# A change to a kernel

A Trainium2 kernel in Tile for eight cores. Each change is traced through the code before it is run; then its result is given, and at the end why.

## The inputs

From the reference program:

~~~python
D_MODEL = 1024
BATCH = 1
SEQ = 1024
DEPTH = 1
GRID_W = 64
N_HEADS_A = 8
HEAD_DIM = 64
W_ATTN = N_HEADS_A * HEAD_DIM
WIN_H = 8
WIN_W = 16
N_BLOCKS_B = 8
BLOCK_W = 64
W_LRU = N_BLOCKS_B * BLOCK_W
CONV_W = 4
C_LRU = 8.0
SPLITS = (W_ATTN, W_ATTN, W_ATTN, W_ATTN, W_LRU, W_LRU, D_MODEL, D_MODEL)
D_IN = sum(SPLITS)
ALPHA = (2 * DEPTH) ** 0.25
BETA = (8 * DEPTH) ** -0.25
LN_EPS = 1e-5
kernel_name = "hybrid_natten_rglru_deepnorm_encoder"
_drawn_inputs = setup_float32
def setup_float32(seed: int = 0) -> dict:
    key = jax.random.key(0)
    ks = jax.random.split(key, 16)
    f32 = jnp.float32
    D = D_MODEL
    x = jax.random.normal(ks[0], (BATCH, SEQ, D), f32)
    emb_ln_g = 1.0 + 0.01 * jax.random.normal(ks[1], (D,), f32)
    emb_ln_b = 0.01 * jax.random.normal(ks[2], (D,), f32)
    w_in = jax.random.normal(ks[3], (DEPTH, D, D_IN), f32) * D ** -0.5
    rpb = 0.1 * jax.random.normal(ks[4], (DEPTH, N_HEADS_A, 2 * WIN_H - 1, 2 * WIN_W - 1), f32)
    conv_w = jax.random.normal(ks[5], (DEPTH, CONV_W, W_LRU), f32) * CONV_W ** -0.5
    conv_b = 0.01 * jax.random.normal(ks[6], (DEPTH, W_LRU), f32)
    lru_gate_w = jax.random.normal(ks[7], (DEPTH, 2, 2, N_BLOCKS_B, BLOCK_W, BLOCK_W), f32) * BLOCK_W ** -0.5
    lru_gate_b = 0.01 * jax.random.normal(ks[8], (DEPTH, 2, 2, N_BLOCKS_B, BLOCK_W), f32)
    a_c = jax.random.uniform(ks[9], (DEPTH, 2, W_LRU), f32, 0.9, 0.999)
    a_base = a_c ** (1.0 / C_LRU)
    lru_lambda = jnp.log(a_base) - jnp.log1p(-a_base)
    w_branch_attn = jax.random.normal(ks[10], (DEPTH, W_ATTN, D), f32) * (W_ATTN ** -0.5) * BETA
    w_branch_lru = jax.random.normal(ks[11], (DEPTH, W_LRU, D), f32) * (W_LRU ** -0.5) * BETA
    b_merge = 0.01 * jax.random.normal(ks[12], (DEPTH, 2, D), f32)
    w_out = jax.random.normal(ks[13], (DEPTH, D, D), f32) * (D ** -0.5) * BETA
    ln_g = 1.0 + 0.01 * jax.random.normal(ks[14], (DEPTH, D), f32)
    ln_b = 0.01 * jax.random.normal(ks[15], (DEPTH, D), f32)
    return {"x": x, "emb_ln_g": emb_ln_g, "emb_ln_b": emb_ln_b, "w_in": w_in, "rpb": rpb,
            "conv_w": conv_w, "conv_b": conv_b, "lru_gate_w": lru_gate_w, "lru_gate_b": lru_gate_b,
            "lru_lambda": lru_lambda, "w_branch_attn": w_branch_attn, "w_branch_lru": w_branch_lru,
            "b_merge": b_merge, "w_out": w_out, "ln_g": ln_g, "ln_b": ln_b}
def setup_float32(seed=0):
    import zlib
    import numpy as np
    out = dict(_drawn_inputs(seed))
    spreads = {}
    factors = {'emb_ln_g': 5.257,
     'emb_ln_b': 4.091,
     'rpb': 8.0,
     'conv_b': 5.943,
     'lru_gate_b': 64.0,
     'w_branch_attn': 3.997,
     'b_merge': 35.963,
     'ln_g': 33.115,
     'ln_b': 32.956}
    for name, (base, spread) in spreads.items():
        noise = np.random.default_rng([zlib.crc32(name.encode()), seed]).standard_normal(out[name].shape)
        drawn = base * np.exp(spread * noise) if base else spread * noise
        out[name] = __import__('jax').numpy.asarray(drawn.astype(out[name].dtype))
    for name, factor in factors.items():
        out[name] = (out[name] * factor).astype(out[name].dtype)
    return out
def setup_inputs():
    return {k: jnp.asarray(v).astype(jnp.bfloat16) for k, v in setup_float32(0).items()}
~~~

## The kernel

This version passes the check below. Parts that the changes do not touch are left out, as marked.

~~~python
import contextlib
import math
import ml_dtypes
import numpy as np
import concourse.bass as bass
import concourse.tile as tile
from concourse import mybir
from concourse.replica_groups import get_cc_xor_peer_info
F32 = mybir.dt.float32
BF = mybir.dt.bfloat16
ACT = mybir.ActivationFunctionType
OP = mybir.AluOpType
AX = mybir.AxisListType
ALPHA = 2.0 ** 0.25
# ... lines 15 to 17 left out
GROUPS = [list(range(8))]
# ... lines 19 to 29 left out
    rs = np.clip(np.arange(rows) - 4, 0, 8)
    cs = np.clip(np.arange(cols) - 8, 0, 48)
    q = np.zeros((64, rows, cols), np.float32)
    k = np.zeros((64, rows, cols), np.float32)
    for a in range(9):
        q[a] = (rs == a)[:, None]
        kr = np.arange(rows)
        k[a] = np.where((kr >= a) & (kr < a + 8), 0.0, BIG)[:, None]
    for a in range(49):
        q[9 + a] = (cs == a)[None, :]
        kc = np.arange(cols)
        k[9 + a] = np.where((kc >= a) & (kc < a + 16), 0.0, BIG)[None, :]
    q = q.reshape(64, 2, 8, 4, 16)[:, :, ::-1, :, ::-1].transpose(0, 1, 3, 2, 4)
    return np.ascontiguousarray(q.reshape(64, 1024)).astype(ml_dtypes.bfloat16), k.reshape(64, 1024).astype(ml_dtypes.bfloat16)
def _route(arm, r, xor):
    p = get_cc_xor_peer_info(arm.logical, xor)
    return r ^ xor, p.peer_pid, p.peer_routing_id, p.peer_dma_mask
def _split_masks(routes):
    far = [i for i, t in enumerate(routes) if t[3] != 0xFFFF]
    near = [i for i, t in enumerate(routes) if t[3] == 0xFFFF]
    used = 0
    masks = [0] * len(routes)
    for i in far + near:
        n = 0
        for e in range(16):
            if n < 2 and (routes[i][3] >> e) & 1 and not (used >> e) & 1:
                masks[i] |= 1 << e
                used |= 1 << e
                n += 1
        assert n == 2
    return masks
def _ap(t, offset, dims):
    return bass.AP(t, offset, dims)
def kernel(tc, ins, outs):
    nc = tc.nc
    out = outs[0]
    x = ins["x"]
    w_in = ins["w_in"]
    ET = mybir.EngineType
    def hd(a):
        return a.tensor if isinstance(a, bass.AP) else a
    qm_np, km_np = _mask_tables()
    bf = ml_dtypes.bfloat16
    ident_d = nc.inline_tensor(np.eye(128).astype(bf), name="ident_c")
    qm_d = nc.inline_tensor(qm_np, name="qmask_c")
    km_d = nc.inline_tensor(km_np, name="kmask_c")
    sel = np.zeros((128, 2, 128), np.float32)
    sel[4:6, 0] = 1.0
    sel[0:2, 1] = 1.0
    sel_d = nc.inline_tensor(sel.reshape(128, 256).astype(bf), name="sel_c")
    pid = {}
    with contextlib.ExitStack() as es:
        cp = es.enter_context(tc.sbuf_pool(name="const", bufs=1))
        wk = es.enter_context(tc.sbuf_pool(name="work", bufs=2))
        wk4 = es.enter_context(tc.sbuf_pool(name="work4", bufs=4))
        pm = es.enter_context(tc.psum_pool(name="pmm", bufs=4))
# ... lines 86 to 92 stand in the diff
        wr = T("wr", [128, 3, 8, 128])
        BASES = [2560, 2048, 512, 1024, 0, 1536]
        ident2 = T("ident2", [128, 128])
        ident = ident2[:, :]
        vecs = T("vecs", [32, 128])
        selt = T("selt", [128, 2, 128])
        def xload(t0, n):
            nc.sync.dma_start(xall[:, t0:t0 + n, :], x[0, t0 * 128:(t0 + n) * 128, :].rearrange("(i p) f -> p i f", p=128))
        def wslice(j):
            nc.sync.dma_start(wr[:, j // 2, :, 64 * (j % 2):64 * (j % 2) + 64], w_in[0].rearrange("(k p) c -> p k c", p=128)[:, :, bass.ds(pid["sp"] * 64 + BASES[j], 64)])
        xo = T("xo", [128, 1024])
        PAD = 160
        rpad = dp.tile([1, PAD * 2 + 465], BF, name="rpad")
        rph = ins["rpb"][0, 0].rearrange("a b -> (a b)").unsqueeze(0)
        rt = rpad[:, :]
        pid["act"] = nc.scalar.partition_id()
        nc.scalar.dma_start(xo[:], x[0, bass.ds(pid["act"] * 128, 128), :])
        nc.sync.dma_start(ident2[:], ident_d[:, :])
# ... lines 111 to 118 stand in the diff
        for j in range(2, 4):
            wslice(j)
# ... lines 121 to 130 stand in the diff
        epsc = T("epsc", [128, 4], F32)
        for c, val in enumerate((EPS, EPS / (ALPHA * ALPHA), 1e-30, math.log(0.5))):
            nc.vector.memset(epsc[:, c:c + 1], val)
        u2 = T("u2", [128, 1027])
        nc.gpsimd.memset(u2[:, 0:2], 0.0)
        nc.gpsimd.memset(u2[:, 1024:1027], 0.0)
        gw = T("gw", [128, 2, 128])
        nc.gpsimd.memset(gw[:], 0.0)
        bz = T("bz", [128, 8, 2])
        cw = T("cw", [128, 4])
        for d in range(2):
            nc.gpsimd.dma_start(cw[64 * d:64 * d + 64], _ap(hd(ins["conv_w"]), 0, [[1, 64], [64, 4]]), allow_slow_non_contiguous=True)
        lam = T("lam", [128, 1])
        nc.gpsimd.dma_start(lam[:], ins["lru_lambda"][0].rearrange("a c -> (a c)").unsqueeze(1))
        cb = T("cb", [128, 1])
        nc.gpsimd.dma_start(cb[:], _ap(hd(ins["conv_b"]), 0, [[0, 2], [1, 64], [1, 1]]), allow_slow_non_contiguous=True)
        gb = T("gb", [128, 2])
        qT = T("qT", [128, 1024])
        kT = T("kT", [128, 1024])
        def warmup(n):
# ... lines 151 to 162 stand in the diff
            nc.vector.tensor_copy(vT[:], vps[:])
            nc.vector.tensor_scalar(hb[:], vps[:, 16:32], 0.5, None, OP.mult)
        wrow = T("wrow", [6, 3, 128])
# ... lines 166 to 172 stand in the diff
            nc.vector.scalar_tensor_tensor(wcol[:, c, 2:3], ps[:, 0:1], -1.0, wcol[:, c, 0:1], OP.mult, OP.subtract)
            nc.vector.tensor_copy(wcol[:, c, 3:4], ps[:, 1:2])
        def sums_t(c):
            pst = pt.tile([6, 128], BF, name="tr")
            nc.tensor.transpose(pst[:], wcol[:, c, :], ident)
            nc.vector.tensor_copy(wrow[:, c, :], pst[:])
        xT = T("xT", [128, 8, 1024])
        mvs = T("mvs", [128, 2], F32)
        rstd = T("rstd", [128, 1], F32)
        cols = T("cols", [128, 6])
        rowo = T("rowo", [6, 128])
        rows6 = T("rows6", [6, 1024])
        rsb = T("rsb", [128, 1024], F32)
        def stats_a():
            st = wk.tile([128, 2, 6], F32, name="st")
            for c in range(2):
                nc.vector.bn_stats(st[:, c, :], xo[:, c * 512:(c + 1) * 512])
            nc.vector.bn_aggr(mvs[:], st[:].rearrange("p a b -> p (a b)"))
            lv = wk.tile([128, 1], F32, name="lv")
            nc.scalar.activation(lv[:], mvs[:, 1:2], ACT.Ln, bias=epsc[:, 0:1])
            nc.scalar.activation(rstd[:], lv[:], ACT.Exp, scale=-0.5)
            nc.scalar.activation(cols[:, 3:4], lv[:], ACT.Exp, scale=0.5)
            nc.vector.tensor_copy(cols[:, 0:3:2], mvs[:, 0:1].broadcast_to([128, 2]))
            nc.vector.tensor_tensor(cols[:, 1:2], mvs[:, 0:1], cols[:, 0:1], OP.subtract)
# ... lines 197 to 203 stand in the diff
                (recv,) = cc.sems
                for arm in tc.SwitchCoreId([ET.Pool], n=128):
                    r = arm.logical % 8
                    routes = [_route(arm, r, xr) for xr in range(8)]
                    masks = _split_masks(routes)
                    cc.remote_dma_fused([
                        bass.RemoteDMATransfer(dma_engine_mask=m, src=rowo[:],
# ... lines 211 to 236 stand in the diff
            nc.tensor.matmul(ps[:], wrow[:, c, :], rows6[:, HS[hf]], start=False, stop=True)
        zb = T("zb", [64, 1024])
        szb = T("szb", [64, 1024])
# ... lines 240 to 255 stand in the diff
                src = _ap(ps.tensor, ps[64:128, c0:c0 + 1].offset, [pp, [cstep, 2], [64, 8], [1, 32]])
# ... lines 257 to 268 stand in the diff
            nc.scalar.activation(sza[64:128, sl], za[64:128, sl], ACT.Tanh, scale=0.5)
            nc.gpsimd.tensor_tensor(sza[64:128, sl], sza[64:128, sl], za[64:128, sl], OP.mult)
            nc.gpsimd.tensor_tensor(sza[64:128, sl], sza[64:128, sl], za[64:128, sl], OP.add)
        lsm = T("lsm", [128, 6], F32)
        gbh = T("gbh", [128, 2], F32)
        cbf = T("cbf", [128, 1], F32)
        dg = T("dg", [128, 2, 2, 64])
        def lru_consts_act():
            nc.scalar.activation(lsm[:, 0:1], lam[:], ACT.Abs)
            nc.scalar.activation(lsm[:, 1:2], lsm[:, 0:1], ACT.Exp, scale=-1.0)
            nc.scalar.activation(lsm[:, 2:3], lsm[:, 1:2], ACT.Ln, bias=1.0)
        def lru_consts():
            nc.vector.tensor_scalar(lsm[:, 3:4], lam[:], -1.0, 0.0, OP.mult, OP.max)
            nc.vector.tensor_tensor(lsm[:, 3:4], lsm[:, 3:4], lsm[:, 2:3], OP.add)
            nc.vector.tensor_scalar(lsm[:, 4:5], lsm[:, 3:4], -4.0, None, OP.mult)
            nc.vector.tensor_scalar(lsm[:, 5:6], lsm[:, 3:4], 4.0, None, OP.mult)
            nc.vector.tensor_scalar(gbh[:], gb[:], 0.5, None, OP.mult)
            nc.vector.tensor_copy(cbf[:], cb[:])
            for d in range(2):
                bc = [64, 2, 2, 64]
                nc.gpsimd.tensor_tensor(dg[64 * d:64 * d + 64], ident[64 * d:64 * d + 64, 64 * d:64 * d + 64].unsqueeze(1).unsqueeze(1).broadcast_to(bc),
                                        cw[64 * d:64 * d + 64, d:4:2].unsqueeze(2).unsqueeze(3).broadcast_to(bc), OP.mult)
        uc = T("uc", [128, 1024])
        tr_ = T("th_r", [128, 1024], F32)
        ti = T("th_i", [128, 1024], F32)
        la = T("la", [128, 1024], F32)
        lq = T("lq", [128, 1024], F32)
        lm = T("lm", [128, 1024], F32)
        hh = T("hh", [128, 1024])
        hl = T("hl", [128, 1], F32)
        def lru_conv(hf):
            ps = pm.tile([128, 512], F32, name="mm")
            for j in range(2):
                nc.tensor.matmul(ps[:], dg[:, j, :, :].rearrange("p a b -> p (a b)"), u2[:, hf * 512 + 2 * j:hf * 512 + 2 * j + 512], start=(j == 0), stop=(j == 1))
            nc.vector.tensor_scalar(uc[0:64, HS[hf]], ps[0:64, :], cbf[0:64, :], None, OP.add)
            nc.scalar.activation(uc[64:128, HS[1 - hf]], ps[64:128, ::-1], ACT.Identity, bias=cbf[64:128, :])
        def lru_gate(c, g, dst):
            ps = pm.tile([128, 512], F32, name="mm")
            nc.tensor.matmul(ps[:], gw[:, g, :], uc[:, HS[c]], start=True, stop=True)
            nc.scalar.activation(dst[:, HS[c]], ps[:], ACT.Tanh, scale=0.5, bias=gbh[:, g:g + 1])
        def lru_b(c):
            sl = HS[c]
            nc.scalar.activation(la[:, sl], tr_[:, sl], ACT.Exp, scale=lsm[:, 4:5], bias=lsm[:, 4:5])
            nc.scalar.activation(lq[:, sl], tr_[:, sl], ACT.Tanh, scale=lsm[:, 5:6], bias=lsm[:, 5:6])
            nc.gpsimd.tensor_tensor(lm[:, sl], la[:, sl], la[:, sl], OP.mult)
        def lru_i(c):
            sl = HS[c]
            nc.vector.scalar_tensor_tensor(ti[:, sl], ti[:, sl], 1.0, uc[:, sl], OP.add, OP.mult)
        def lru_m(c):
            sl = HS[c]
            nc.vector.scalar_tensor_tensor(lm[:, sl], lm[:, sl], 1.0, lq[:, sl], OP.add, OP.mult)
        def lru_sq(c):
# ... lines 321 to 331 stand in the diff
                nc.vector.tensor_copy(hl[:], hh[:, 511:512])
        yt = T("yt", [128, 1024])
        def lru_y(hf):
            sl = HS[hf]
# ... lines 336 to 342 stand in the diff
        ub = dp.tile([3, 16, 23 * 32], BF, name="ub")
        def late_small_loads():
            q = nc.gpsimd
            for d in range(2):
                q.dma_start(gb[64 * d:64 * d + 64], _ap(hd(ins["lru_gate_b"]), 128 * d, [[1, 64], [64, 2]]), allow_slow_non_contiguous=True)
# ... lines 348 to 354 stand in the diff
            ut = ub[:, :, :]
# ... lines 356 to 375 stand in the diff
            q.dma_start(lngb[:, 0, :], _ap(hd(ins["ln_g"]), 0, [[0, 128], [1, 1024]]))
            q.dma_start(lngb[:, 1, :], _ap(hd(ins["ln_b"]), 0, [[0, 128], [1, 1024]]))
        va = T("va", [128, 4, 4, 64])
        k3 = kT[:, :].rearrange("p (r c) -> p r c", c=64)
        z3 = sza[:, :].rearrange("p (r c) -> p r c", c=64)
        y3 = yt[:, :].rearrange("p (r c) -> p r c", c=64)
        def v_tr():
            vps2 = pt.tile([128, 4, 4, 64], BF, name="tr")
            for rc in range(4):
                for g in range(4):
                    nc.tensor.transpose(vps2[:, rc, g, :], vTt[64:128, g, 4 * rc:4 * rc + 4, :].rearrange("p r c -> p (r c)"), ident[64:128, 64:128])
            nc.vector.tensor_copy(va[:], vps2[:])
        def att_s(R, g):
            ps = pm.tile([128, 384], F32, name="mm")
            qs = slice(R * 512 + g * 128, R * 512 + g * 128 + 128)
            nc.tensor.matmul(ps[:], qT[:, qs], k3[:, 4 * R:4 * R + 12, K0[g]:K0[g] + 32], start=True, stop=False)
            nc.tensor.matmul(ps[:], ident, bias[:, R * 3 + KIND[g], :], start=False, stop=True)
            mx = wk4.tile([128, 1], F32, name="mx")
            nc.vector.tensor_reduce(mx[:], ps[:], AX.X, OP.max, negate=True)
            p = wk4.tile([128, 384], BF, name="p")
            sm = wk4.tile([128, 1], F32, name="sm")
            nc.scalar.activation(p[:], ps[:], ACT.Exp, bias=mx[:], accum_out=sm[:])
            return p, sm
        def att_n(pair):
            p, sm = pair
            rv = wk4.tile([128, 1], F32, name="rv")
# ... lines 402 to 413 stand in the diff
                nc.tensor.matmul(po[64:128, g, :], va[:, R + c, g, :], pT[:, c, :], start=(c == 0), stop=(c == 2), tile_position=(0, 64))
# ... lines 415 to 446 stand in the diff
        def gate_act(b4):
# ... lines 448 to 455 stand in the diff
            for arm in tc.SwitchCoreId([ET.Pool], n=128):
                r = arm.logical % 8
                routes = [_route(arm, r, xr) for xr in range(8)]
                masks = _split_masks(routes)
                cc.remote_dma_fused([
                    bass.RemoteDMATransfer(dma_engine_mask=m, src=src[p0:p0 + 64, d * 128:(d + 1) * 128],
                                           dst=bass.Dst(dst_t[64 * (r % 2):64 * (r % 2) + 64, r // 2, :], rid=rid, pnc=pnc, write_sem=sem.sem))
                    for (d, pnc, rid, _), m in zip(routes, masks) if d in ranks])
        bps = {}
        def branch_b(hb2):
            pb = pm.tile([128, 4, 128], F32, name="mm")
            for m in range(4):
                mc = hb2 * 4 + m
                for j in range(4):
                    nc.tensor.matmul(pb[:, m, :], wb[:, j, mc * 128:(mc + 1) * 128], ybr[:, j, :], start=(j == 0), stop=(j == 3))
# ... lines 471 to 477 stand in the diff
            pa = pm.tile([128, 4, 128], F32, name="mm")
            for m in range(4):
                mc = hb2 * 4 + m
# ... lines 481 to 598 stand in the diff
        branch_a(0)
        branch_a(1)
        fin = T("fin", [128, 1024])
        st2 = T("st2", [128, 3, 6], F32)
        parts = [(0, 512), (512, 768), (768, 1024)]
        pos = [pm.tile([128, c1 - c0], F32, name="mm") for c0, c1 in parts]
        for kh in range(2):
            for pi, (c0, c1) in enumerate(parts):
                if kh == 0:
                    for kc in range(c0 // 128, c1 // 128):
                        nc.tensor.matmul(pos[pi][:, kc * 128 - c0:kc * 128 - c0 + 128], ho[:, kc, :], ident, start=(kc * 128 == c0), stop=False, skip_group_check=True)
                for k in range(4 * kh, 4 * kh + 4):
                    nc.tensor.matmul(pos[pi][:], mT[:, k, :], wo[:, k, c0:c1], start=False, stop=(k == 7), skip_group_check=True)
        for pi in range(3):
            nc.vector.bn_stats(st2[:, pi, :], pos[pi][:])
        mv2 = T("mv2", [128, 2], F32)
        nc.vector.bn_aggr(mv2[:], st2[:].rearrange("p a b -> p (a b)"))
        rs2 = T("rs2", [128, 1], F32)
        nmr = T("nmr", [128, 1], F32)
        tn = T("tn", [128, 512], F32)
        t1b = T("t1b", [128, 512])
        nc.scalar.activation(rs2[:], mv2[:, 1:2], ACT.Ln, bias=epsc[:, 1:2])
        nc.scalar.activation(rs2[:], rs2[:], ACT.Exp, scale=-0.5)
        nc.vector.scalar_tensor_tensor(tn[:], pos[0][:], mv2[:, 0:1], lngb[:, 0, HS[0]], OP.subtract, OP.mult)
        nc.vector.scalar_tensor_tensor(nmr[:], mv2[:, 0:1], -1.0, rs2[:], OP.mult, OP.mult)
        nc.vector.scalar_tensor_tensor(fin[:, HS[0]], tn[:], rs2[:], lngb[:, 1, HS[0]], OP.mult, OP.add)
        for pi in (1, 2):
            nc.scalar.activation(t1b[:, 256 * (pi - 1):256 * pi], pos[pi][:], ACT.Identity, scale=rs2[:], bias=nmr[:])
        nc.vector.tensor_tensor(t1b[:], t1b[:], lngb[:, 0, HS[1]], OP.mult)
        nc.vector.tensor_tensor(fin[:, HS[1]], t1b[:], lngb[:, 1, HS[1]], OP.add)
        ga = xall
        with tc.collective(replica_groups=GROUPS, shared_outs=[ga[:]], sems=4) as cc:
            for arm in tc.SwitchCoreId([mybir.EngineType.Pool], n=128):
                r = arm.logical % 8
                if r == 0:
                    cc.wait_entry_barrier(synchronizes=[ga[:]])
                    for n in range(2):
                        cc.wait_inc(cc.sems[2 * n], 3 * 16, acquire=[ga[:, 1:4, HS[n]]])
                        cc.wait_inc(cc.sems[2 * n + 1], 4 * 8, acquire=[ga[:, 4:8, HS[n]]])
                else:
                    _, pnc, rid, mask = _route(arm, r, r)
                    for n in range(2):
                        cc.remote_dma(ga[:, r, HS[n]], fin[:, HS[n]], remote_sem=cc.sems[2 * n + (r >= 4)], pid=pnc, routing_id=rid, dma_engine_mask=mask)
        o3 = out[0].rearrange("(r p) f -> p r f", p=128)
        for arm in tc.SwitchCoreId([mybir.EngineType.SP], n=128):
            if arm.logical % 8 == 0:
                for n in range(2):
                    nc.sync.dma_start(o3[:, 0, HS[n]], fin[:, HS[n]])
                    nc.sync.dma_start(o3[:, 1:4, HS[n]], ga[:, 1:4, HS[n]])
                    nc.sync.dma_start(o3[:, 4:8, HS[n]], ga[:, 4:8, HS[n]])
~~~

## The check

Each version is built for the chip and then run in the instruction-level simulator with its race detector on. The run must end, and the outputs must be finite and agree with the reference within bounds. A version can fail by a data race, a semaphore race, a deadlock, NaN or inf, wrong values, a read of memory that it has not written, or a refusal by the build. The simulator fills memory that was never written with NaN and refuses most reads of bytes that still belong to an earlier tile. Tile gives a tile its slot at its first write; tiles of one tag take their slots in the order in which the code first writes them, while other ready work may be reordered; a deadlock over slots is found when the kernel is built.

## Change 1, to the kernel above

~~~diff
--- before.py
+++ after.py
@@ -86,7 +86,7 @@
         pt = es.enter_context(tc.psum_pool(name="ptr", bufs=3))
         pv = es.enter_context(tc.psum_pool(name="ppv", bufs=1))
         dp = es.enter_context(tc.tile_pool(name="dram", bufs=1, space=bass.MemoryType.DRAM))
-        es.enter_context(tc.manual_schedule(engines={ET.PE, ET.Activation, ET.SP}))
+        es.enter_context(tc.manual_schedule(engines={ET.PE, ET.Activation, ET.SP, ET.DVE}))
         def T(name, shape, dt=BF):
             return cp.tile(shape, dt, name=name)
         xall = T("xall", [128, 8, 1024])
@@ -111,8 +111,8 @@
         xload(0, 2)
         nc.sync.dma_start(vecs[0:8, :], ins["emb_ln_g"][:].rearrange("(k p) -> k p", p=128))
         nc.sync.dma_start(vecs[8:16, :], ins["emb_ln_b"][:].rearrange("(k p) -> k p", p=128))
+        nc.sync.dma_start(vecs[16:32, :], ins["b_merge"][0].rearrange("t (k p) -> (t k) p", p=128))
         xload(2, 2)
-        nc.sync.dma_start(vecs[16:32, :], ins["b_merge"][0].rearrange("t (k p) -> (t k) p", p=128))
         pid["sp"] = nc.sync.partition_id()
         for j in range(2):
             wslice(j)
@@ -121,10 +121,10 @@
         nc.sync.dma_start(selt[:], sel_d[:, :].rearrange("p (a b) -> p a b", a=2))
         for t in (4, 6):
             xload(t, 2)
-        nc.sync.dma_start(rpad[:, PAD:PAD + 465], rph)
-        nc.sync.dma_start(_ap(rt.tensor, rt.offset, [[PAD + 465, 2], [1, PAD]]), _ap(rph.tensor, rph.offset, [[0, 2], [1, PAD]]))
         for j in range(4, 6):
             wslice(j)
+        nc.sync.dma_start(rpad[:, PAD:PAD + 465], rph)
+        nc.sync.dma_start(_ap(rt.tensor, rt.offset + 0, [[PAD + 465, 2], [1, PAD]]), _ap(rph.tensor, rph.offset, [[0, 2], [1, PAD]]))
         nc.scalar.preload_act_table_set("natural_log_exp_and_others")
         warm = T("warm", [128, 512])
         nc.vector.memset(warm[:], 0.0)
@@ -151,12 +151,12 @@
             ps = pm.tile([128, 512], F32, name="mm")
             for _ in range(n):
                 nc.tensor.matmul(ps[:], warm[:, 0:128], warm[:], start=True, stop=True)
-        warmup(12)
+        warmup(10)
         vT = T("vT", [128, 32], F32)
         vB = T("vB", [128, 16])
         hb = T("hb", [128, 16], F32)
         def vec_prep():
-            vps = pt.tile([128, 32], BF, name="tr")
+            vps = pm.tile([128, 32], BF, name="mm")
             nc.tensor.transpose(vps[:], vecs[:], ident[0:32, 0:32])
             nc.vector.tensor_copy(vB[:], vps[:, 0:16])
             nc.vector.tensor_copy(bz[:], vps[:, 0:16].rearrange("p (a k) -> p k a", a=2))
@@ -166,7 +166,7 @@
         wcol = T("wcol", [128, 3, 6])
         nc.gpsimd.memset(wcol[:], 0.0)
         def sums(c):
-            ps = pm.tile([128, 2], F32, name="mm")
+            ps = pt.tile([128, 2], F32, name="tr")
             for k in range(8):
                 nc.tensor.matmul(ps[:], wr[:, c, k, :], bz[:, k, :], start=(k == 0), stop=(k == 7))
             nc.vector.tensor_scalar(wcol[:, c, 0:2], ps[:, 0:1].broadcast_to([128, 2]), -1.0, None, OP.mult)
@@ -197,7 +197,9 @@
         def stats_b():
             nc.vector.tensor_copy(cols[:, 4:5], rstd[:])
             nc.vector.tensor_tensor(cols[:, 5:6], rstd[:], cols[:, 4:5], OP.subtract)
-            ps = pt.tile([6, 128], BF, name="tr")
+            nc.vector.scalar_tensor_tensor(mvs[:, 1:2], mvs[:, 0:1], -1.0, rstd[:], OP.mult, OP.mult)
+        def stats_send():
+            ps = pm.tile([6, 128], BF, name="mm")
             nc.tensor.transpose(ps[:], cols[:], ident)
             nc.vector.tensor_copy(rowo[:], ps[:])
             with tc.collective(replica_groups=GROUPS, shared_outs=[rows6[:]], sems=1) as cc:
@@ -211,26 +213,40 @@
                                                dst=bass.Dst(rows6[:, r * 128:(r + 1) * 128], rid=rid, pnc=pnc, write_sem=recv.sem))
                         for (dst, pnc, rid, _), m in zip(routes, masks)])
                 cc.wait_inc(recv, 16, acquire=[rows6[:]])
+        ho = T("ho", [128, 8, 128])
+        xn = T("xn", [128, 1024])
+        def own_norm():
+            nc.vector.tensor_scalar(xn[:], xo[:], rstd[:], mvs[:, 1:2], OP.mult, OP.add)
+        def own_tr():
+            tp = pm.tile([128, 8, 128], BF, name="mm")
+            for k in range(8):
+                nc.tensor.transpose(tp[:, k, :], xn[:, k * 128:(k + 1) * 128], ident)
+            return tp
+        def own_ev(tp, ks):
+            for k in ks:
+                nc.scalar.activation(ho[:, k, :], tp[:, k, :], ACT.Identity, scale=vT[:, k:k + 1], bias=vT[:, 8 + k:9 + k])
         def row_bc(hf):
             pb = pm.tile([128, 512], F32, name="mm")
             nc.tensor.matmul(pb[:], selt[0:6, 0, :], rows6[:, HS[hf]], start=True, stop=True)
             nc.scalar.activation(rsb[:, HS[hf]], pb[:], ACT.Copy)
         HS = [slice(0, 512), slice(512, 1024)]
-        def trans(hf, kk):
-            tr = pt.tile([128, 2, 512], BF, name="tr")
-            for k2 in range(2):
-                for i in range(4):
-                    k = 2 * kk + k2
-                    nc.tensor.transpose(tr[:, k2, i * 128:(i + 1) * 128], xall[:, 4 * hf + i, k * 128:(k + 1) * 128], ident)
+        def tr_tiles():
+            return [pt.tile([128, 2, 512], BF, name="tr") for _ in range(3)] + [pv.tile([128, 2, 512], BF, name="pv")]
+        def tr_mm(trs, hf, kk, pr):
             for k2 in range(2):
                 k = 2 * kk + k2
-                if k2 == 0:
-                    nc.scalar.activation(xT[:, k, HS[hf]], tr[:, k2, :], ACT.Copy, scale=vT[:, k:k + 1])
-                else:
-                    nc.vector.tensor_scalar(xT[:, k, HS[hf]], tr[:, k2, :], vT[:, k:k + 1], None, OP.mult)
-        def proj(hf, c):
-            ps = pm.tile([128, 512], F32, name="mm")
-            for k in range(8):
+                for i in (2 * pr, 2 * pr + 1):
+                    nc.tensor.transpose(trs[kk][:, k2, i * 128:(i + 1) * 128], xall[:, 4 * hf + i, k * 128:(k + 1) * 128], ident)
+        def tr_ev(trs, hf, k, act):
+            tr = trs[k // 2]
+            if act:
+                nc.scalar.activation(xT[:, k, HS[hf]], tr[:, k % 2, :], ACT.Copy, scale=vT[:, k:k + 1])
+            else:
+                nc.vector.tensor_scalar(xT[:, k, HS[hf]], tr[:, k % 2, :], vT[:, k:k + 1], None, OP.mult)
+        def proj(hf, c, ps=None, ks=range(8)):
+            if ps is None:
+                ps = pm.tile([128, 512], F32, name="mm")
+            for k in ks:
                 nc.tensor.matmul(ps[:], wr[:, c, k, :], xT[:, k, HS[hf]], start=(k == 0), stop=False)
             return ps
         def proj_end(ps, hf, c):
@@ -240,16 +256,20 @@
         za = T("za", [128, 1024])
         sza = T("sza", [128, 1024])
         vTt = T("vTt", [128, 4, 16, 32])
-        def ev_u(ps, hf):
+        def ev_u2(ps, hf):
             sl = HS[hf]
             nc.vector.tensor_tensor(u2[0:64, 2 + hf * 512:2 + hf * 512 + 512], ps[64:128, :], rsb[64:128, sl], OP.mult)
             nc.scalar.activation(u2[64:128, 1 + hf * 512:1 + hf * 512 + 512], u2[0:64, 2 + hf * 512:2 + hf * 512 + 512], ACT.Copy)
+        def ev_zb(ps, hf):
+            sl = HS[hf]
             nc.vector.tensor_tensor(zb[:, sl], ps[0:64, :], rsb[0:64, sl], OP.mult)
             nc.scalar.activation(szb[:, sl], zb[:, sl], ACT.Tanh, scale=0.5)
-            nc.vector.scalar_tensor_tensor(szb[:, sl], szb[:, sl], 1.0, zb[:, sl], OP.add, OP.mult)
-        def ev_kv(ps, hf):
+            nc.gpsimd.tensor_tensor(szb[:, sl], szb[:, sl], zb[:, sl], OP.mult)
+            nc.gpsimd.tensor_tensor(szb[:, sl], szb[:, sl], zb[:, sl], OP.add)
+        def ev_k(ps, hf):
             sl = HS[hf]
             nc.vector.scalar_tensor_tensor(kT[0:64, sl], ps[0:64, :], 0.125, rsb[0:64, sl], OP.mult, OP.mult)
+        def ev_v(ps, hf):
             pp = list(ps[64:128, 0:1].ap[0])
             rp = list(rsb[64:128, 0:1].ap[0])
             for g0, gs, c0, cstep in ((0, 3, 0, 32), (1, 1, 8, 16)):
@@ -257,12 +277,14 @@
                 rsv = _ap(rsb.tensor, rsb[64:128, hf * 512 + c0:hf * 512 + c0 + 1].offset, [rp, [cstep, 2], [64, 8], [1, 32]])
                 dst = (vTt[64:128, 0:4:3, :, :] if gs == 3 else vTt[64:128, 1:3, :, :])[:, :, 8 * hf:8 * hf + 8, :]
                 nc.vector.tensor_tensor(dst, src, rsv, OP.mult)
-        def ev_qz(ps, hf):
+        def ev_q(ps, hf):
             sl = HS[hf]
             src = ps[0:64, :].rearrange("p (r g c) -> p r g c", g=4, c=16)[:, ::-1, :, ::-1]
             rsv = rsb[0:64, sl].rearrange("p (r g c) -> p r g c", g=4, c=16)[:, ::-1, :, ::-1]
             dst = qT[0:64, sl].rearrange("p (g r c) -> p r g c", g=4, c=16)
             nc.vector.tensor_tensor(dst, src, rsv, OP.mult)
+        def ev_za(ps, hf):
+            sl = HS[hf]
             nc.vector.tensor_tensor(za[64:128, sl], ps[64:128, :], rsb[64:128, sl], OP.mult)
         def silu_a(hf):
             sl = HS[hf]
@@ -321,11 +343,13 @@
             sl = HS[c]
             nc.scalar.activation(lm[:, sl], lm[:, sl], ACT.Ln, bias=epsc[:, 2:3])
             nc.scalar.activation(lm[:, sl], lm[:, sl], ACT.Exp, scale=0.5, bias=epsc[:, 3:4])
+        def lru_x(c):
+            sl = HS[c]
+            if c == 0:
+                nc.gpsimd.memset(lm[:, 0:1], 0.5)
+            nc.gpsimd.tensor_tensor(ti[:, sl], ti[:, sl], lm[:, sl], OP.mult)
         def lru_scan(c):
             sl = HS[c]
-            if c == 0:
-                nc.vector.memset(lm[:, 0:1], 0.5)
-            nc.vector.tensor_tensor(ti[:, sl], ti[:, sl], lm[:, sl], OP.mult)
             init = 0.0 if c == 0 else hl[:, 0:1]
             nc.vector.tensor_tensor_scan(hh[:, sl], la[:, sl], ti[:, sl], init, OP.mult, OP.add)
             if c == 0:
@@ -336,7 +360,7 @@
             ps = pm.tile([64, 512], F32, name="mm")
             nc.tensor.matmul(ps[:], ident[:, 0:64], hh[:, sl], start=True, stop=False)
             nc.tensor.matmul(ps[:], ident[:, 64:128], hh[:, HS[1 - hf]][:, ::-1], start=False, stop=True)
-            nc.vector.scalar_tensor_tensor(yt[0:64, sl], ps[:], 0.5, szb[:, sl], OP.mult, OP.mult)
+            nc.vector.scalar_tensor_tensor(yt[0:64, sl], ps[:], 0.25 / ALPHA, szb[:, sl], OP.mult, OP.mult)
         K0 = [0, 8, 24, 32]
         KIND = [0, 1, 1, 2]
         bias = T("bias", [128, 6, 384])
@@ -348,7 +372,12 @@
             for d in range(2):
                 q.dma_start(gw[64 * d:64 * d + 64, :, 64 * d:64 * d + 64],
                             ins["lru_gate_w"][0, d, :, 0].rearrange("g d e -> d g e"))
-        def bias_loads():
+        wg = T("wg", [128, 8, 2048])
+        wb = T("wb", [128, 4, 1024])
+        wa = T("wa", [128, 4, 1024])
+        wo = T("wo", [128, 8, 1024])
+        lngb = T("lngb", [128, 2, 1024])
+        def bulk_loads():
             q = nc.sync
             q.dma_start(qT[64:128, :], qm_d[:, :])
             q.dma_start(kT[64:128, :], km_d[:, :])
@@ -356,20 +385,16 @@
             for s in range(3):
                 q.dma_start(ub[s].rearrange("p (r j) -> p r j", j=32),
                             _ap(rt.tensor, rt.offset + PAD - 4 * 31 - 8 * s, [[1, 16], [31, 23], [1, 32]]))
+            def wgl(c):
+                q.dma_start(wg[:, :, c * 512:(c + 1) * 512],
+                            w_in[0].rearrange("(k p) c -> p k c", p=128)[:, :, 3072 + c * 512:3072 + (c + 1) * 512])
+            wgl(0)
             for R in range(2):
                 for s in range(3):
                     q.dma_start(bias[:, R * 3 + s, :],
                                 _ap(ut.tensor, ut.offset + s * 16 * 736 + (4 - 4 * R) * 32, [[32, 8], [736, 16], [1, 384]]))
-        wg = T("wg", [128, 8, 2048])
-        wb = T("wb", [128, 4, 1024])
-        wa = T("wa", [128, 4, 1024])
-        wo = T("wo", [128, 8, 1024])
-        lngb = T("lngb", [128, 2, 1024])
-        def bulk_loads():
-            q = nc.sync
-            for c in range(4):
-                q.dma_start(wg[:, :, c * 512:(c + 1) * 512],
-                            w_in[0].rearrange("(k p) c -> p k c", p=128)[:, :, 3072 + c * 512:3072 + (c + 1) * 512])
+            for c in range(1, 4):
+                wgl(c)
             q.dma_start(wb[:], ins["w_branch_lru"][0].rearrange("(j p) n -> p j n", p=128))
             q.dma_start(wa[:], ins["w_branch_attn"][0].rearrange("(j p) n -> p j n", p=128))
             q.dma_start(wo[:], ins["w_out"][0].rearrange("(k p) n -> p k n", p=128))
@@ -402,12 +427,15 @@
             nc.vector.reciprocal(rv[:], sm[:])
             nc.vector.tensor_scalar(p[:], p[:], rv[:], None, OP.mult)
             return p
-        def att_t(R, g, p):
+        def att_t(R, g, p, act=False):
             tp = pt.tile([128, 3, 128], BF, name="tr")
             for c in range(3):
                 nc.tensor.transpose(tp[:, c, :], p[:, c * 128:(c + 1) * 128], ident)
             pT = wk.tile([128, 3, 128], BF, name="pT")
-            nc.vector.tensor_copy(pT[:], tp[:])
+            if act:
+                nc.scalar.activation(pT[:], tp[:], ACT.Copy)
+            else:
+                nc.vector.tensor_copy(pT[:], tp[:])
             return pT
         def att_v(R, g, pT, po):
             for c in range(3):
@@ -415,32 +443,13 @@
         def att_out(R, po):
             for g in range(4):
                 nc.vector.scalar_tensor_tensor(y3[64:128, 8 * R:8 * R + 8, 16 * g:16 * g + 16],
-                                               po[64:128, g, ::-1].rearrange("p (r c) -> p r c", c=16), 0.5,
+                                               po[64:128, g, ::-1].rearrange("p (r c) -> p r c", c=16), 0.25 / ALPHA,
                                                z3[64:128, 8 * R:8 * R + 8, 16 * g:16 * g + 16], OP.mult, OP.mult)
-        ho = T("ho", [128, 8, 128])
-        hof = T("hof", [128, 8, 128], F32)
-        mub = T("mub", [128, 128], F32)
-        rso = T("rso", [128, 128], F32)
         sg = T("sg", [128, 16, 128])
-        def own_rows():
-            po_ = pm.tile([128, 2, 128], F32, name="mm")
-            pid["pe"] = nc.tensor.partition_id()
-            pid["pool"] = nc.gpsimd.partition_id()
-            own = rows6[:, bass.ds(pid["pe"] * 128, 128)]
-            nc.tensor.matmul(po_[:, 0, :], selt[0:6, 1, :], own, start=True, stop=True)
-            nc.tensor.matmul(po_[:, 1, :], selt[0:6, 0, :], own, start=True, stop=True)
-            nc.scalar.activation(mub[:], po_[:, 0, :], ACT.Copy)
-            nc.scalar.activation(rso[:], po_[:, 1, :], ACT.Copy)
-            bc = [128, 8, 128]
-            gq = nc.gpsimd
-            gq.tensor_tensor(hof[:], mub[:].unsqueeze(1).broadcast_to(bc), vT[:, 0:8].unsqueeze(2).broadcast_to(bc), OP.mult)
-            gq.tensor_tensor(hof[:], xT[:, :, bass.ds(pid["pool"] * 128, 128)], hof[:], OP.subtract)
-            gq.tensor_tensor(hof[:], hof[:], rso[:].unsqueeze(1).broadcast_to(bc), OP.mult)
-            gq.tensor_tensor(ho[:], hof[:], vT[:, 8:16].unsqueeze(2).broadcast_to(bc), OP.add)
         gps = {}
         def gate_mm(mc):
             if mc % 4 == 0:
-                gps[mc // 4] = pm.tile([128, 4, 128], F32, name="mm")
+                gps[mc // 4] = pt.tile([128, 4, 128], F32, name="tr") if mc // 4 == 2 else pm.tile([128, 4, 128], F32, name="mm")
             ps = gps[mc // 4]
             for k in range(8):
                 nc.tensor.matmul(ps[:, mc % 4, :], wg[:, k, mc * 128:(mc + 1) * 128], ho[:, k, :], start=(k == 0), stop=(k == 7))
@@ -448,8 +457,6 @@
             for m in range(4):
                 mc = b4 * 4 + m
                 nc.scalar.activation(sg[:, mc, :], gps[b4][:, m, :], ACT.Tanh, scale=0.5, bias=hb[:, mc:mc + 1])
-            hs = 0.5 / ALPHA
-            nc.vector.tensor_scalar(sg[:, b4 * 4:b4 * 4 + 4, :], sg[:, b4 * 4:b4 * 4 + 4, :], hs, hs, OP.mult, OP.add)
         ybr = T("ybr", [128, 4, 128])
         yar = T("yar", [128, 4, 128])
         def send(cc, src, p0, dst_t, ranks, sem):
@@ -471,7 +478,7 @@
             bps[hb2] = pb
         def branch_m(hb2):
             t2 = cp.tile([128, 4, 128], F32, name=f"t2_{hb2}")
-            nc.vector.tensor_tensor(t2[:], bps[hb2][:], sg[:, 8 + hb2 * 4:12 + hb2 * 4, :], OP.mult)
+            nc.vector.scalar_tensor_tensor(t2[:], sg[:, 8 + hb2 * 4:12 + hb2 * 4, :], 1.0, bps[hb2][:], OP.add, OP.mult)
             bps[hb2] = t2
         mT = T("mT", [128, 8, 128])
         def branch_a(hb2):
@@ -481,118 +488,136 @@
                 for j in range(4):
                     nc.tensor.matmul(pa[:, m, :], wa[:, j, mc * 128:(mc + 1) * 128], yar[:, j, :], start=(j == 0), stop=(j == 3))
             t1 = wk.tile([128, 4, 128], F32, name="t1")
-            nc.vector.tensor_tensor(t1[:], pa[:], sg[:, hb2 * 4:hb2 * 4 + 4, :], OP.mult)
+            nc.vector.scalar_tensor_tensor(t1[:], sg[:, hb2 * 4:hb2 * 4 + 4, :], 1.0, pa[:], OP.add, OP.mult)
             nc.vector.tensor_tensor(mT[:, hb2 * 4:hb2 * 4 + 4, :], t1[:], bps[hb2][:], OP.add)
-        dve_order = tc.manual_schedule(engines={ET.DVE})
-        dve_order.__enter__()
+        trs = tr_tiles()
+        for kk in range(4):
+            tr_mm(trs, 0, kk, 0)
         stats_a()
         vec_prep()
         warmup(3)
         stats_b()
+        for kk in range(2):
+            tr_mm(trs, 0, kk, 1)
+        stats_send()
+        for kk in range(2, 4):
+            tr_mm(trs, 0, kk, 1)
         late_small_loads()
-        bias_loads()
         bulk_loads()
-        for kk in range(4):
-            trans(0, kk)
+        for k in range(8):
+            tr_ev(trs, 0, k, k % 2 == 0)
+        own_norm()
         lru_consts_act()
         nc.scalar.preload_act_table_set("exp_and_others")
+        pz0 = proj(0, 0)
+        op_ = own_tr()
+        own_ev(op_, range(8))
         sums(0)
-        pz0 = proj(0, 0)
+        pk0 = proj(0, 1)
+        sums(1)
+        lru_consts()
         sums_t(0)
-        sums(1)
-        pk0 = proj(0, 1)
         sums_t(1)
+        trs = tr_tiles()
+        for kk in range(4):
+            tr_mm(trs, 1, kk, 0)
         row_bc(0)
+        for kk in range(4):
+            tr_mm(trs, 1, kk, 1)
+            for k in (2 * kk, 2 * kk + 1):
+                tr_ev(trs, 1, k, k in (0, 2, 4))
+        row_bc(1)
         proj_end(pz0, 0, 0)
-        lru_consts()
-        ev_u(pz0, 0)
         proj_end(pk0, 0, 1)
-        dve_order.__exit__(None, None, None)
-        for kk in range(4):
-            trans(1, kk)
-        row_bc(1)
-        ev_kv(pk0, 0)
+        ev_u2(pz0, 0)
         pz1 = proj(1, 0)
         proj_end(pz1, 1, 0)
-        ev_u(pz1, 1)
-        own_rows()
         sums(2)
+        ev_u2(pz1, 1)
+        ev_zb(pz0, 0)
+        ev_zb(pz1, 1)
         pq0 = proj(0, 2)
         sums_t(2)
         proj_end(pq0, 0, 2)
+        ev_k(pk0, 0)
         lru_conv(0)
         lru_conv(1)
-        ev_qz(pq0, 0)
+        ev_v(pk0, 0)
         pk1 = proj(1, 1)
+        proj_end(pk1, 1, 1)
+        ev_q(pq0, 0)
+        ev_za(pq0, 0)
         lru_gate(0, 0, tr_)
         lru_gate(0, 1, ti)
-        proj_end(pk1, 1, 1)
+        ev_k(pk1, 1)
+        ev_v(pk1, 1)
+        pq1 = proj(1, 2, None, range(4))
         lru_gate(1, 0, tr_)
         lru_gate(1, 1, ti)
-        ev_kv(pk1, 1)
+        proj(1, 2, pq1, range(4, 8))
+        proj_end(pq1, 1, 2)
+        lru_i(0)
         lru_b(0)
+        tiles = [(R, g) for R in range(2) for g in range(4)]
+        ps_, pts, pns = {}, {}, {}
+        ps_[0] = att_s(*tiles[0])
+        ev_q(pq1, 1)
+        v_tr()
+        ps_[1] = att_s(*tiles[1])
         lru_b(1)
+        ev_za(pq1, 1)
         silu_a(0)
-        pq1 = proj(1, 2)
-        proj_end(pq1, 1, 2)
-        ev_qz(pq1, 1)
-        v_tr()
-        tiles = [(R, g) for R in range(2) for g in range(4)]
-        ps_, pts = {}, {}
-        ps_[0] = att_s(*tiles[0])
-        gate_mm(0)
-        gate_mm(1)
-        ps_[1] = att_s(*tiles[1])
-        gate_mm(2)
-        gate_mm(3)
-        ps_[2] = att_s(*tiles[2])
         silu_a(1)
-        gate_act(0)
-        lru_i(0)
-        lru_i(1)
-        lru_m(0)
-        lru_m(1)
-        nc.scalar.preload_act_table_set("natural_log_exp_and_others")
-        lru_sq(0)
+        pns[0] = att_n(ps_[0])
         pos_ = [pv.tile([128, 4, 128], F32, name="pv"), None]
         with tc.collective(replica_groups=GROUPS, shared_outs=[ybr[:], yar[:]], sems=2) as cc:
             sb_, sa_ = cc.sems
-            gsch = {0: [4], 1: [5], 2: [6], 3: [7], 4: [8, 9], 5: [10, 11], 6: [], 7: []}
             for i in range(8):
-                gl = list(gsch[i])
-                pn = att_n(ps_[i])
-                pts[i] = att_t(*tiles[i], pn)
-                if i + 3 < 8:
-                    ps_[i + 3] = att_s(*tiles[i + 3])
+                pts[i] = att_t(*tiles[i], pns[i], act=(i >= 5))
+                if i + 2 < 8:
+                    ps_[i + 2] = att_s(*tiles[i + 2])
+                if i + 1 < 8:
+                    pns[i + 1] = att_n(ps_[i + 1])
                 if i == 0:
+                    lru_i(1)
+                    lru_m(0)
+                    lru_m(1)
+                    nc.scalar.preload_act_table_set("natural_log_exp_and_others")
+                elif i == 1:
+                    lru_sq(0)
+                elif i == 2:
                     lru_sq(1)
+                    lru_x(0)
+                elif i == 3:
+                    nc.scalar.preload_act_table_set("exp_and_others")
                     lru_scan(0)
+                    lru_x(1)
+                elif i == 4:
+                    att_out(0, pos_[0])
+                    send(cc, yt, 64, yar, range(0, 4), sa_)
+                    pos_[1] = pv.tile([128, 4, 128], F32, name="pv")
                     lru_scan(1)
-                if i == 1:
-                    nc.scalar.preload_act_table_set("exp_and_others")
-                for mc in gl:
-                    gate_mm(mc)
-                att_v(*tiles[i], pts[i], pos_[tiles[i][0]])
-                if i == 3:
+                    gate_act(0)
+                elif i == 5:
+                    gate_act(1)
+                elif i == 6:
                     lru_y(0)
                     lru_y(1)
                     send(cc, yt, 0, ybr, range(8), sb_)
                     cc.wait_inc(sb_, 16, acquire=[ybr[:]])
-                    att_out(0, pos_[0])
-                    send(cc, yt, 64, yar, range(0, 4), sa_)
-                    pos_[1] = pv.tile([128, 4, 128], F32, name="pv")
-                if i in (3, 5):
-                    gate_act({3: 1, 5: 2}[i])
-                if i == 6:
-                    branch_b(0)
-                if i == 7:
-                    branch_b(1)
+                    gate_act(2)
+                for mc in range(2 * i, 2 * i + 2):
+                    if mc < 12:
+                        gate_mm(mc)
+                att_v(*tiles[i], pts[i], pos_[tiles[i][0]])
             att_out(1, pos_[1])
             send(cc, yt, 64, yar, range(4, 8), sa_)
             cc.wait_inc(sa_, 16, acquire=[yar[:]])
             for mc in range(12, 16):
                 gate_mm(mc)
             gate_act(3)
+            branch_b(0)
+            branch_b(1)
             branch_m(0)
             branch_m(1)
         nc.scalar.preload_act_table_set("natural_log_exp_and_others")
~~~

### Trace

1. Hunks in order.
   - `manual_schedule` gains `ET.DVE` for the whole kernel; the inner `dve_order` goes.
   - The SP loads of `vecs[16:32]` and `rpad` change place.
   - `warmup(12)` becomes 10. `vps` and the stats transpose go to `pm`; `sums` goes to `pt`.
   - `stats_b` rewrites `mvs[:, 1:2]`, and its tail becomes `stats_send`; `own_norm`, `own_tr` and `own_ev` replace `own_rows`.
   - `trans` splits into `tr_tiles`/`tr_mm`/`tr_ev` with three `pt` tiles and one `pv`; `proj` takes `ps` and `ks`.
   - The evacuations split; szb's tail goes to Pool; `lru_x` moves to Pool.
   - Scales become `0.25 / ALPHA`, and the `hs` step on `sg` goes.
   - `bias_loads` merges into `bulk_loads`; `att_t` gets an ACT branch; `gps[2]` goes to `pt`; the main order is rewritten.

2. SP loads. The first `rpad` write covers 160..624; the second, `[[PAD + 465, 2], [1, PAD]]`, covers 0..159 and 625..784, all 785 elements. `ub` reads it later in `bulk_loads`, and `bias` reads `ub` after that. `rt.offset + 0` changes nothing. `wgl(0)` lands between `ub` and `bias` but touches only `wg`, which is now allocated above. Order and names close.

3. Is the new `ho` the same quantity? `nc.vector.scalar_tensor_tensor(mvs[:, 1:2], mvs[:, 0:1], -1.0, rstd[:], ...)` gives -mean*rstd. The earlier reader of that column is the `lv` Ln activation. `rstd` itself derives from `lv`, so the overwrite follows that read through a true dependency. `xn` = xo*rstd - mean*rstd. `own_ev` gives vT[k]*xn + vT[8+k]; `vecs` rows 0..7 hold `emb_ln_g` and rows 8..15 `emb_ln_b`. `xo` is the core's own 128 rows, so `ho[:, k, :]` is feature by row, as the old formula was. Both pointer scalars of `own_norm` are F32, which meets the same-dtype rule. All `ho` columns are written by `range(8)` before `gate_mm`.

4. Scales. Formerly `sg` became (0.5/ALPHA)(tanh+1) and y carried 0.5. Now both y halves carry 0.25/ALPHA and both branches compute (sg+1)*psum. The products agree. Each new `scalar_tensor_tensor` has one PSUM input, `bps` or `pa`, and SBUF `sg`; the Trainium skill's PSUM page allows at most one. The op order (sg add 1.0) mult psum is right. szb = tanh*zb + zb equals the old (tanh+1)*zb, on SBUF only, so Pool may do it.

5. `pt` (3 slots) and `pv` (1), by first write.
   - `trs`: three in `pt`, the fourth in `pv`, written kk = 0..3 by `tr_mm(trs, 0, kk, 0)`. Can a `pt` allocation precede their release? The next is `sums(0)`, after `tr_ev` for all eight k on ACT and DVE. Those wait for PE writes above them and for `vT`, and for nothing below them.
   - `sums(0)`, `sums(1)`, `sums_t(0)`, `sums_t(1)`: each is freed by DVE copies ahead of the second `trs`. `lru_consts` sits between them on DVE and waits for `gb`, a Pool load, and `lsm` from ACT. Pool may first wait for the peers' rows, but every core's row send precedes its own `wait_inc` and depends on nothing in `sums`. No loop.
   - Second `trs`: eight evictions again (ACT at 0, 2, 4). Then `sums(2)`, `sums_t(2)`, `v_tr`, `att_t`.
   - `gps[2]` holds one slot from i=4 to `gate_act(2)` at i=6; `att_t(5)` and `att_t(6)` still have two.
   - `pv`: trs[3] twice, `pos_[0]`, then `pos_[1]`. At i=4 `att_out(0, ...)` precedes `att_v` of tile 4, while tiles 0..3 finished at i=3.

6. `pm`, 4 slots. Warmup, `vps`, warmup and the stats transpose are freed early. Then pz0, op_, pk0, row_bc(0) make four. row_bc(1) needs one: op_ is freed by `own_ev`, ahead on ACT. Then pz0, pk0, pz1, pq0 make four. `lru_conv(0)` is a fifth: pz0's last reader is `ev_zb(pz0, 0)`, ahead of the convolution on DVE. `lru_conv(1)` takes pz1's, freed by `ev_zb(pz1, 1)`. pk1 can take a convolution slot or pk0's; `ev_v(pk0, 0)` is earlier in DVE order. Gates 0 with pk1 and pq0 make four; pq0 ends at `ev_za(pq0, 0)`, pk1 at `ev_v(pk1, 1)`, both before pq1. During the second gates: pq1 plus gates, freed by ACT.

7. Attention loop in `pm`. att_s(0) and att_s(1) run beside pq1, freed by `ev_za(pq1, 1)`. At i=0, att_s(2) then gps[0]; i=2, att_s(4) then gps[1]; i=4, att_s(6), `gate_act(0)`, and gps[2] in `pt`; i=5, att_s(7), `gate_act(1)`; i=6, two `lru_y` tiles. At most gps[0], gps[1] and two scores. Counts by hand: mc 0..3 end at i=1, 4..7 at i=3, 8..11 at i=5, each before its `gate_act`. Tail: gps[3], two `pb`, then `pa`; `branch_m` frees `pb` ahead of the `pos` tiles. No slot cycle.

8. Could fixed DVE order form a cycle with PE and ACT? At trip i DVE runs the `att_t` copy (i<5), the max of i+2, then `att_n(i+1)`. The max needs only PE's scores; `att_n(i+1)` needs the Exp issued one trip earlier. At i=5 the `pT` copy is on ACT and follows only earlier ACT work, such as the Exps and `gate_act(0)`, and the transposes of `p`. At i=7 neither guard fires, and `pns[7]` was made at i=6. `p` has four buffers and three live. This closes.

9. Split projection: `proj(1, 2, pq1, range(4, 8))` gives start=False throughout; `start` occurred at k=0 in that bank, and the gates between use other tiles. `proj_end` then stops it. Does splitting transposes across pr 0 and 1 lose data? The Trainium skill's PSUM page says a 2-byte transpose overwrites and does not accumulate; runs of 128 are even and aligned, so the halves stay. `tr_ev` comes only after both halves.

10. LRU values. `lru_i(0)` follows gates 0 and both convolutions. At i=0 `lru_m(0)`, `lru_m(1)`; i=1 `lru_sq(0)`; i=2 `lru_sq(1)`, `lru_x(0)`; i=3 scan 0, `lru_x(1)`; i=4 scan 1; i=6 `lru_y`. The Pool memset of `lm[:, 0:1]` is traced after the Exp on `lm` and before the product that reads it. All operands are SBUF F32, and nothing else reads `lm` later. Pool's memset and product touch the same partitions, so no core reads another's bytes.

11. ACT tables: Ln at i=1 and i=2 lies between the preload of `natural_log_exp_and_others` at i=0 and that of `exp_and_others` at i=3; Exp is in both sets. All Tanh of `lru_b` and `silu_a` precede the first, `gate_act` follows the second. `own_ev` uses Identity, a filler function.

12. Sends now go yar(0..3), ybr, yar(4..7). For ybr each core receives 8 sends of 2 engines = 16. For yar each core falls in exactly one rank range, again 8*2 = 16. Each wait follows that core's own sends, so peers cannot block each other, and separate semaphores keep counts apart. The first send reads `yt[64:128, 0:512]`, complete after `att_out(0)`; `lru_y` writes partitions 0..63 and `att_out(1)` writes columns from 512.

13. Space: `hof`, `mub`, `rso` (5 KiB) go, `xn` (2 KiB) arrives. It shrinks.

14. Weighing: no fault found. The riskiest new access is `pq0` and the convolutions taking `pm` slots under fixed DVE order; `ev_zb(pz0, 0)` and `ev_zb(pz1, 1)`, placed earlier, close it. Remaining doubt is Pool compute inside the second collective, which no printed line forbids. The forecast is a pass.

Verdict before the run: it passes the check (chance of passing: 85 in 100).

### Result

The version passed the check.

## Why change 1 passed

A near version deadlocked:

~~~text
concourse.bass_interp.DeadlockException: Deadlock detected!
Tile tr_547 (needed by I-548, InstMatmult from kernel.py::177) is waiting for a slot of tag 'tr' (without tag= or offset=, a tile's tag is its name) of pool 'ptr' (bufs=3); all of that tag's slots are held by tr_527, tr_528, tr_529.
If the tiles on a line above must be live at the same time, raise bufs= for their tag or give some of them another tag.
Core 0, ins I-549, InstTensorCopy from kernel.py::178 deadlocked waiting for instruction I-548, InstMatmult from kernel.py::177 to complete in instruction I-549
[cut]
~~~

From that version to this one:

~~~diff
--- before.py
+++ after.py
@@ -518,8 +518,8 @@
         lru_consts()
         sums_t(0)
+        sums_t(1)
         trs = tr_tiles()
         for kk in range(4):
             tr_mm(trs, 1, kk, 0)
-        sums_t(1)
         row_bc(0)
         for kk in range(4):
~~~

The tightest place is tag `tr` of pool `ptr`, three slots, under fixed PE order. The second `trs = tr_tiles()` takes all three (its fourth tile is in `pv`). They are released only when the `tr_ev` reads finish, and those also need the second half, `tr_mm(trs, 1, kk, 1)`.

Any other `tr` tile first written on PE between the two halves therefore asks for a slot that only later PE work can free. Here `sums_t(1)` stands before `trs = tr_tiles()`. Its `pst` is copied out by `nc.vector.tensor_copy(wrow[:, c, :], pst[:])`, which waits for nothing in the new `trs`, so its slot comes free for them.

The near version ran `sums_t(1)` after `tr_mm(trs, 1, kk, 0)`. Its message fits: `tr_547`, needed by matmult I-548, finds the slots held by `tr_527`, `tr_528`, `tr_529`, and copy I-549 waits on I-548. I-548 is `sums_t(1)`'s transpose and I-549 its copy; the three holders are the second `trs` tiles. Tiles and instructions share one count here, and the `pv` tile and the sixteen transposes of `tr_mm(trs, 1, kk, 0)` fill the numbers 530 to 546.

The slot limit comes from `bufs=3` and the message; the fixed PE order comes from `manual_schedule`. Tile finds this deadlock while building, so the near version gives no program.

The trace in hindsight. The forecast was right. Step 5 decided it: it puts the four `sums` and `sums_t` tiles "ahead of the second `trs`", freed by DVE copies, which is the order the near version broke. It did not spell out that a `tr` tile between the two `tr_mm` halves would close a cycle.

One sentence of step 5 is false: Pool does not wait for the peers' rows ahead of the `gb` load. `cc.wait_inc(recv, 16, acquire=[rows6[:]])` only declares the count and holds no engine; this core's later accesses of `rows6` wait for it. The step's "No loop" stands all the more. The waits that step 12 weighs hold no engine either, so its conclusion stands too.

The result settles, for the checker, step 14's doubt about Pool compute inside the second collective and the `pm` slot order of steps 6 and 7. It settles nothing about a chip.

To carry over. When a change splits the filling of a group of tiles that takes every slot of a tag, under a fixed engine order, check that no other tile of that tag is first written between the two halves.
